# A change to a kernel

A Trainium2 kernel in raw Bass. Each change is traced through the code before it is run; then its result is given, and at the end why.

## The inputs

From the reference program:

~~~python
D_MODEL = 1024
BATCH = 1
SEQ = 256
DEPTH = 1
CHUNK = 64
N_META = 16
HEAD_DIM = 64
Q_BLOCK = 128
POOL_WINDOWS = (2, 4, 8, 16)
N_POOL_GROUPS = 4
POOL_WIDTH = D_MODEL // 4
POOL_GROUP = POOL_WIDTH // N_POOL_GROUPS
FOX_HEADS = (3 * D_MODEL // 8) // HEAD_DIM
FOX_WIDTH = FOX_HEADS * HEAD_DIM
SB_HEADS = (3 * D_MODEL // 8) // HEAD_DIM
SB_WIDTH = SB_HEADS * HEAD_DIM
MIX_WIDTH = POOL_WIDTH + FOX_WIDTH + SB_WIDTH
IN_WIDTH = POOL_WIDTH + 3 * FOX_WIDTH + FOX_HEADS + 3 * SB_WIDTH
IN_SPLITS = (
    POOL_WIDTH,
    POOL_WIDTH + FOX_WIDTH,
    POOL_WIDTH + 2 * FOX_WIDTH,
    POOL_WIDTH + 3 * FOX_WIDTH,
    POOL_WIDTH + 3 * FOX_WIDTH + FOX_HEADS,
    POOL_WIDTH + 3 * FOX_WIDTH + FOX_HEADS + SB_WIDTH,
    POOL_WIDTH + 3 * FOX_WIDTH + FOX_HEADS + 2 * SB_WIDTH,
)
D_FF = ((8 * D_MODEL // 3 + 255) // 256) * 256
EPS = 1e-6
MIX_WIDTH_2 = D_MODEL
CONV_WIDTH = MIX_WIDTH_2 // 2
CONV_GROUPS = 8
CONV_K = 3
MLSTM_HEADS = 4
CHUNK_2 = 128
def setup_inputs(seed=0):
    out = dict(first_inputs(seed))
    for name, value in second_inputs(seed + 1).items():
        if name != "x":
            out[name + "_2"] = value
    return out
def setup_inputs(seed=0):
    import zlib
    import numpy as np
    out = dict(_drawn_inputs(seed))
    spreads = {}
    factors = {'conv_b_2': 5.061, 'gate_i_bias_2': 8.0, 'mlstm_norm_2': 3.255, 'norm_ffn2_post_2': 3.669}
    for name, (base, spread) in spreads.items():
        noise = np.random.default_rng([zlib.crc32(name.encode()), seed]).standard_normal(out[name].shape)
        drawn = base * np.exp(spread * noise) if base else spread * noise
        out[name] = __import__('jax').numpy.asarray(drawn.astype(out[name].dtype))
    for name, factor in factors.items():
        out[name] = (out[name] * factor).astype(out[name].dtype)
    return out
~~~

## The kernel

This version passes the check below. Parts that the changes do not touch are left out, as marked.

~~~python
from contextlib import ExitStack
import numpy as np
import concourse.bass as bass
from concourse import mybir
F32 = mybir.dt.float32
F32R = mybir.dt.float32r
ALU = mybir.AluOpType
ACT = mybir.ActivationFunctionType
AX_X = mybir.AxisListType.X
P = 128
D = 1024
KT = D // P
META = 16
SEQ = 256
TOK = META + SEQ
TT = SEQ // P
FF = 2816
GROUPS = FF // 256
UNIT = 2048
SLOTS = 3
EPS = 1e-6
NEG = -1e30
HD = 64
HEADS = 6
PAIRS = HEADS // 2
ATT = HEADS * HD
POOL = 256
ZC = 416
BLK = [(0, 256, 0), (256, 144, 112), (400, 16, 240)]
MH = 4
DV = 128
CONV = 512
N_IN, N_OUT, N_FFN, N_MIX = 10, 4, 3 * GROUPS, 12
U_IN = 0
U_OUT = U_IN + N_IN
U_FFN = [U_OUT + N_OUT, U_OUT + N_OUT + N_FFN, 0]
U_MIX = U_FFN[1] + N_FFN
U_MIXOUT = U_MIX + N_MIX
U_FFN[2] = U_MIXOUT + N_OUT
UNITS = U_FFN[2] + N_FFN
FOX0, FL0, SB0 = POOL, POOL + 3 * ATT, POOL + 3 * ATT + HEADS
IN_KIND = [("u", 0, 0), ("u", 0, 1)] + [(what, s, j) for s in range(2) for j in range(PAIRS)
                                        for what in ("qvk" if (s, j) == (1, 2) else "qkv")]
IN_TILES = [P * j if what == "u" else (FOX0, SB0)[s] + "qkv".index(what) * ATT + P * j for what, s, j in IN_KIND]
MIX_TILES = ([1536 + P * i for i in range(2)] + [1792 + P * i for i in range(2)]
             + [2048 + P * i for i in range(4)] + [2560 + P * i for i in range(4)]
             + [base + P * i for half in (0, 2) for i, base in
                ((half, 512), (half, 1024), (half + 1, 512), (half + 1, 1024), (half, 0), (half + 1, 0))])
MIX_KIND = ["q", "k", "v", "v", "o", "o", "ch", "ch", "b", "ch", "ch", "b"]
MIXOUT_ORDER = [4, 0, 1, 5, 2, 3, 6, 7]
V_NORM = {}
# ... lines 52 to 57 left out
NVEC = _at
W_FL, W_GATE, W_POOL = 0, 8 * HEADS, 8 * HEADS + 8 * 16
NSMALL = W_POOL + 2 * 64
C_AT = {}
# ... lines 62 to 66 left out
NCONST = _at
ONES = 144
C_EXACT = C_AT["neg_after"][0]
# ... lines 70 to 73 left out
    def put(name, value):
        at, n = C_AT[name]
        value = np.asarray(value, np.float32)
        c[:value.shape[0], at:at + n] = value.reshape(value.shape[0], n)
# ... lines 78 to 87 left out
    put("pick", (p[:, :, None] < HD) & (p[:, :, None] % 32 == np.arange(HEADS)[None, :, None] + np.zeros((1, 1, P))))
    return c
def schedule_first():
    slots = [("proj", i) for i in range(len(IN_TILES))] + [("out", i) for i in range(KT)]
    after = {s: [] for s in range(len(slots))}
    after[1].append(("gates", 0))
    after[3].append(("gates_turn", 0))
    after[4].append(("decay", 0))
    after[7].append(("pool", 0))
    for n, s in enumerate((5, 8, 11, 14, 17, 19)):
        after[s].append(("values", n))
    for j in range(PAIRS):
        after[(11, 13, 15)[j]].append(("fox_norm", j))
        after[(19, 22, 24)[j]].append(("sb_norm", j))
    for h in range(HEADS):
        s = (6, 7, 8, 9, 11, 12)[h]
        after[s].append(("fox_score", h))
        after[s + 1].append(("fox_turn", h))
        after[s + 2].append(("fox_apply", h))
        after[(14, 15, 17, 18, 20, 21)[h]].append(("sb_score", h))
        after[(15, 16, 18, 19, 21, 22)[h]].append(("sb_later", h))
        after[(16, 17, 19, 20, 22, 23)[h]].append(("sb_apply", h))
    rank = {"gates": 0, "gates_turn": 0, "decay": 0, "values": 0, "pool": 5, "fox_norm": 1, "sb_norm": 1, "fox_apply": 2,
            "sb_apply": 2, "fox_turn": 3, "sb_later": 3, "fox_score": 4, "sb_score": 4}
    return [st for s, slot in enumerate(slots)
            for st in [slot] + sorted(after[s], key=lambda e: rank[e[0]])]
def schedule_second():
    slots = [("munit", n) for n in range(N_MIX)] + [("mout", n) for n in range(N_OUT)]
    after = {s: [] for s in range(len(slots))}
    after[0].append(("mgates", 0))
    after[1].append(("mgates_turn", 0))
    after[2].append(("mdecay", 0))
    for v in range(2):
        after[3 + v].append(("mvalues", v))
    for h in range(MH):
        after[(7, 9, 12, 13)[h]].append(("ml_norm", h))
        after[6 + 2 * h].append(("ml_apply", h))
        after[5 + 2 * h].append(("ml_turn", h))
        after[3 + 2 * h].append(("ml_score", h))
        after[3 + 2 * h].append(("ml_weigh", h))
    return [st for s, slot in enumerate(slots)
            for st in [slot] + sorted(after[s], key=lambda e: e[0] in ("ml_score", "ml_weigh"))]
DIRECTION = {(0, 1): (0, 0, 256), (0, 0): (0, 256, 128), (1, 1): (128, 0, 128), (1, 0): (0, 128, 256)}
UNIT_BANK = [n % 2 for n in range(N_MIX - 1)] + [6]
ML_BANK = [7, 7, 7, 4]
ML_TURN = [3, 3, 3, 5]
CHANNEL = {6: 0, 7: 1, 9: 2, 10: 3}
FIRST = schedule_first()
SECOND = schedule_second()
ARENA = 12700
LAST = [U_FFN[0] - 1, U_FFN[1] - 1, U_MIX - 1, U_FFN[2] - 1, UNITS - 1]
HALVES = [(tt, h) for tt in range(TT) for h in range(2)]
X_PER = [4, 8, 4, 4, 4]
R_PER = [2, 4, 4, 4, 2]
X_BEFORE = [sum(X_PER[:i]) for i in range(6)]
R_BEFORE = [3 + sum(R_PER[:i]) for i in range(6)]
ACT_ORDER = [("sum", 0, 0), ("sum", 0, 1), ("root", 0, 0), ("sum", 1, 0), ("sum", 1, 1), ("root", 1, 0),
             ("x", 0, 0), ("x", 0, 1), ("root", 0, 1), ("x", 1, 0), ("x", 1, 1), ("root", 1, 1)]
DVE_ORDER = [("sum", 0, 0), ("sum", 0, 1), ("x", 0, 0), ("x", 0, 1), ("sum", 1, 0), ("sum", 1, 1),
             ("x", 1, 0), ("x", 1, 1), ("diag", 0, 0), ("diag", 1, 0)]
ADD_ORDER = [("sum", 0, 0), ("sum", 0, 1), ("sum", 1, 0), ("x", 0, 0), ("sum", 1, 1), ("x", 0, 1),
             ("x", 1, 0), ("x", 1, 1), ("diag", 0, 0), ("diag", 1, 0)]
def act_order(p):
    return {0: [e for e in ACT_ORDER if e[0] == "x" or (e[0] == "root" and e[2] == 1)],
            4: [e for e in ACT_ORDER if e[0] == "sum" or (e[0] == "root" and e[2] == 0)]}.get(p, ACT_ORDER)
def dve_order(p):
    return {0: [e for e in DVE_ORDER if e[0] != "sum"], 1: ADD_ORDER, 4: [e for e in DVE_ORDER if e[0] != "diag"]}.get(p, DVE_ORDER)
def x_at(p, what, tt, h):
    return [e for e in dve_order(p) if e[0] == "x" or (p == 1 and e[0] == "sum")].index((what, tt, h)) + 1
def root_at(p, tt, which):
    return [e for e in act_order(p) if e[0] == "root"].index(("root", tt, which)) + 1
Y_AT, SQ_AT = {}, {}
for _k, _i in FIRST + SECOND:
    if _k in ("fox_norm", "sb_norm", "ml_norm"):
        Y_AT[(_k, _i)] = len(Y_AT)
        SQ_AT[(_k, _i)] = len(SQ_AT)
    if _k == "pool":
        Y_AT[("pool", 0)] = len(Y_AT)
        Y_AT[("pool", 1)] = len(Y_AT)
    if _k == "munit" and MIX_KIND[_i] == "b":
        for _c in ((0, 1) if _i == 8 else (2, 3)):
            Y_AT[("conv", _c)] = len(Y_AT)
BANK3 = [st for st in FIRST if st[0] in ("values", "fox_turn")]
U_TILES, V_TILE = (0, 1), [IN_KIND.index(("v", s, j)) for s in range(2) for j in range(PAIRS)]
K_TILE = [[IN_KIND.index(("k", s, j)) for j in range(PAIRS)] for s in range(2)]
def build_blocks(nc, x_in, meta_in, wstream, ident_in, vecs_in, small_in, const_in, rows_in, out):
    with ExitStack() as ctx:
        def sb(name, shape, dt=F32):
            return ctx.enter_context(nc.sbuf_tensor(name, shape, dt))
        def sem(name):
            return ctx.enter_context(nc.semaphore(name))
        ps = ctx.enter_context(nc.psum_tensor("ps", [P, 8, 512], F32))
        raw = [sb(f"raw{s}", [P, UNIT]) for s in range(SLOTS)]
        whi = [sb(f"whi{s}", [P, UNIT], F32R) for s in range(SLOTS)]
        wlo = [sb(f"wlo{s}", [P, UNIT], F32R) for s in range(SLOTS)]
        xa = sb("xa", [P, KT, 2 * TOK], F32R)
        ya = sb("ya", [P, KT, 2 * SEQ], F32R)
        x = sb("x", [P, TT, D])
        gain_row = sb("gain_row", [P, D])
        xg = sb("xg", [P, TT, D])
        squared = sb("squared", [P, 2, 512])
        diag = sb("diag", [P, TT, P])
        vecs = sb("vecs", [P, NVEC])
        small = sb("small", [P, NSMALL])
        small_hi = sb("small_hi", [P, W_POOL], F32R)
        small_lo = sb("small_lo", [P, W_POOL], F32R)
        ident = sb("ident", [P, P])
        const = sb("const", [P, NCONST])
        exact = sb("exact", [P, NCONST - C_EXACT], F32R)
        ident_r = sb("ident_r", [P, P], F32R)
        eps = sb("eps", [P, 1])
        stat = sb("stat", [P, 40])
        hhi = sb("hhi", [P, 2, 256], F32R)
        hlo = sb("hlo", [P, 2, 256], F32R)
        arena = sb("arena", [P, ARENA])
        def carve(at, *dims):
            n = int(np.prod(dims))
            ap = arena[:, at[0]:at[0] + n]
            at[0] += n
            assert at[0] <= ARENA
            if len(dims) == 2:
                ap = ap.rearrange("p (a b) -> p a b", a=dims[0])
            if len(dims) == 3:
                ap = ap.rearrange("p (a b c) -> p a b c", a=dims[0], b=dims[1])
            return ap
# ... lines 213 to 227 left out
        sb_l = carve(at, ZC)
        sb_s = carve(at, ZC)
        sb_a = carve(at, 2, ZC)
        uT = carve(at, 2, TOK)
        fz = carve(at, TOK)[0:HEADS, :]
        fl = carve(at, TOK)[0:HEADS, :]
        fneg = carve(at, 3, P)
        fstat = carve(at, HEADS, 6)
        wa = carve(pool_at, 2, TOK)
        wb = carve(pool_at, 2, TOK)
        pd = carve(pool_at, 2, SEQ)
        at = [0]
        mq = carve(at, 2, SEQ)
        mk = carve(at, 2, SEQ)
        mvT = carve(at, MH, SEQ)
        mv = carve(at, TT, MH * DV)
        msig = carve(at, MH, SEQ)
        mlog = carve(at, 2, SEQ)
        mc = carve(at, SEQ)
        mu = carve(at, SEQ + 2)
        mtap = carve(at, 2, SEQ)
        mw = carve(at, 2, SEQ)
        mz = carve(at, SEQ)[0:16, :]
        mf = carve(at, SEQ)[0:16, :]
        gneg = carve(at, TT, 2, P)
        gin = carve(at, TT, 2, P)
        negb = carve(at, TT, 2, MH)
        dm = carve(at, TT, 3 * P)
        pw = carve(at, TT, SEQ)
        pv = carve(at, TT, P)
        pt = carve(at, 2, SEQ)
        mstat = carve(at, MH, 24)
        arow = sb("arow", [P, 2 * SEQ], F32R)
        crow = arow[:, 0:TOK]
        ysq = sb("ysq", [P, 2, SEQ])
        yrs = sb("yrs", [P, SEQ])
        ytmp = sb("ytmp", [P, SEQ])
        def two(bank):
            return ps[:, bank, :].rearrange("p (a b) -> p a b", a=2)
        def cst(name, *dims):
            col, n = C_AT[name]
            ap = const[:, col:col + n]
            return ap.rearrange("p (a b) -> p a b", a=dims[0]) if dims else ap
        upto, since, ones = cst("upto"), cst("from"), cst("upto")[:, ONES:ONES + P]
        since_strip = const[:, C_AT["upto"][0] + ONES:C_AT["from"][0] + P]
        def exactly(name):
            col, n = C_AT[name]
            return exact[:, col - C_EXACT:col - C_EXACT + n]
        pick = exactly("pick").rearrange("p (a b) -> p a b", a=HEADS)
        neg_after, neg_before = exactly("neg_after"), exactly("neg_before")
        def vec(name, i=0, n=1):
            return vecs[:, V_NORM[name] + i:V_NORM[name] + i + n]
        landed = [sem(f"unit_landed{s}") for s in range(SLOTS)]
        hi_ready = sem("unit_hi_ready")
        lo_ready = sem("unit_lo_ready")
        unit_used = sem("unit_used")
        x_landed = [sem(f"x_landed{tt}") for tt in range(TT)]
        meta_landed = sem("meta_landed")
        vecs_landed = sem("vecs_landed")
        small_landed = sem("small_landed")
        const_landed = sem("const_landed")
        gain_landed = sem("gain_landed")
        ident_landed = sem("ident_landed")
        eps_set = sem("eps_set")
        meta_squared = sem("meta_squared")
        diag_ready = sem("diag_ready")
        sums_squared = sem("sums_squared")
        xg_ready = sem("xg_ready")
        sums_done = sem("sums_done")
        exact_ready = sem("exact_ready")
        act_step = sem("act_step")
        dve_step = sem("dve_step")
        small_hi_ready = sem("small_hi_ready")
        small_lo_ready = sem("small_lo_ready")
        x_written = sem("x_written")
        root_ready = sem("root_ready")
        norm_turned = sem("norm_turned")
        xa_hi_ready = sem("xa_hi_ready")
        xa_ready = sem("xa_ready")
        even_full = sem("even_full")
        even_taken = sem("even_taken")
        odd_taken = sem("odd_taken")
        values_turned = sem("values_turned")
        values_taken = sem("values_taken")
        half_ready = sem("first_half_unit_ready")
        gates_turned = sem("gates_turned")
        gates_back = sem("gates_token_major")
        gates_done = sem("gates_done")
        gate_abs = sem("gate_abs")
        gate_ln = sem("gate_ln")
        logf_ready = sem("logf_ready")
        decay_done = sem("decay_done")
        decay_row = sem("decay_row")
        fox_scored = sem("fox_scored")
        fox_max = sem("fox_max")
        fox_exp = sem("fox_exp")
        fox_soft = sem("fox_soft")
        fox_turned = sem("fox_turned")
        fox_wide = sem("fox_wide_taken")
        fox_narrow = sem("fox_narrow_taken")
        fox_applied = sem("fox_applied")
        sb_scored = sem("sb_scored")
        sb_ln = sem("sb_ln")
        sb_plus = sem("sb_softplus_ready")
        sb_summed = sem("sb_summed")
        sb_arg = sem("sb_arg")
        sb_weights = sem("sb_weights")
        sb_applied = sem("sb_applied")
        pool_diff = sem("pool_diff")
        pool_mixed = sem("pool_mixed")
        sq_ready = sem("squares_ready")
        sq_summed = sem("squares_summed")
        yrs_ready = sem("yrs_ready")
        y_tmp = sem("y_out_of_psum")
        y_ready = sem("y_ready")
        m_taken = [sem(f"munit_taken{b}") for b in range(2)]
        c_ready = sem("c_ready")
        tap_ready = sem("first_tap_ready")
        mu_ready = sem("mu_ready")
        tap_product = sem("tap_product")
        tap_sum = sem("tap_sum")
        conv_ready = sem("conv_ready")
        o_log = sem("o_log")
        sig_ready = sem("sigmoid_ready")
        pick_ready = sem("row_parts_ready")
        mval_turned = sem("mvalues_turned")
        mval_taken = sem("mvalues_taken")
        ml_scored = sem("ml_scored")
        ml_max = sem("ml_max")
        ml_exp = sem("ml_exp")
        ml_low = sem("ml_floor_ready")
        ml_floor = sem("ml_floor_exp")
        ml_mixed = sem("ml_mixed")
        ml_turned = sem("ml_turned")
        ml_turn_taken = sem("ml_turn_taken")
        ml_applied = sem("ml_applied")
        silu_done = sem("silu_done")
        h_done = sem("h_done")
        hhi_done = sem("h_hi_done")
        hlo_done = sem("h_lo_done")
        stored = sem("stored")
        def half(buf, tt, h):
            return buf[:, tt, h * 512:(h + 1) * 512]
        def wait_sums(engine, p, tt, h):
            b = 2 * tt + h
            if b < 3:
                engine.wait_ge(sums_done, 3 * p + b + 1)
            else:
                engine.wait_ge(unit_used, LAST[p] + 1)
        def wait_taken(engine, n):
            if MIX_KIND[n] == "b":
                engine.wait_ge(y_tmp, Y_AT[("conv", 1 if n == 8 else 3)] + 1)
            elif MIX_KIND[n] == "ch":
                engine.wait_ge(mu_ready, CHANNEL[n] + 1)
            else:
                engine.wait_ge(m_taken[n % 2], n // 2 + 1)
        def in_place(what, s, j):
            if what == "k":
                return kT[s][:, j, 0:TOK]
            return {"u": uT, "q": qT[s], "v": vT}[what][:, j, :]
        def wait_tiles(engine, i):
            engine.wait_ge(even_taken, i // 2 + 1)
            if i:
                engine.wait_ge(odd_taken, (i + 1) // 2)
        def turn_bank(k, kt):
            return ((6, 7, 4, 5) if k == 2 else (6, 7, 0, 1))[kt // 2]
        block = ctx.enter_context(nc.Block())
        @block.sync
        def _(sp):
            for tt in range(TT):
                sp.dma_start(x[:, tt, :], x_in[tt * P:(tt + 1) * P, :]).then_inc(x_landed[tt], 16)
            sp.dma_start(ident[:], ident_in).then_inc(ident_landed, 16)
            sp.dma_start(xm, meta_in).then_inc(meta_landed, 16)
            sp.dma_start(vecs[:], vecs_in).then_inc(vecs_landed, 16)
            sp.dma_start(raw[0][:], wstream[0]).then_inc(landed[0], 16)
            sp.dma_start(small[:], small_in).then_inc(small_landed, 16)
            sp.dma_start(raw[1][:], wstream[1]).then_inc(landed[1], 16)
            sp.dma_start(const[:], const_in).then_inc(const_landed, 16)
            sp.dma_start(raw[2][:], wstream[2]).then_inc(landed[2], 16)
            with sp.Fori(1, UNITS // SLOTS) as turn:
                for s in range(SLOTS):
                    sp.wait_ge(lo_ready, turn * SLOTS + (s + 1 - SLOTS))
                    sp.dma_start(raw[s][:], wstream[bass.ds(turn * SLOTS + s, 1)].rearrange(
                        "o p n -> (o p) n")).then_inc(landed[s], 16)
            for n, (tt, h) in enumerate(HALVES):
                sp.wait_ge(x_written, X_BEFORE[4] + x_at(4, "x", tt, h))
                sp.dma_start(out[tt * P:(tt + 1) * P, h * 512:(h + 1) * 512], half(x, tt, h)).then_inc(stored, 16)
            sp.wait_ge(stored, 16 * len(HALVES))
        @block.gpsimd
        def _(pool):
            for n in range(4):
                if n == 0:
                    pool.wait_ge(unit_used, 1)
                elif n == 1:
                    pool.wait_ge(x_written, X_BEFORE[2])
                else:
                    pool.wait_ge(xg_ready, 4 * (n - 1))
                pool.dma_start(gain_row[:], rows_in[n:n + 1, :].partition_broadcast(P)).then_inc(gain_landed, 16)
                if n == 2:
                    for c in range(4):
                        pool.wait_ge(tap_ready, c + 1)
                        if c:
                            pool.wait_ge(conv_ready, c)
                        for tap in (1, 2):
                            nc.gpsimd.tensor_scalar(mtap[:, tap - 1, :], mu[:, tap:tap + SEQ], vec("conv_w", 4 * tap + c), None,
                                                    ALU.mult).then_inc(tap_product, 1)
                        pool.wait_ge(tap_product, 2 * c + 2)
                        nc.gpsimd.tensor_tensor(mtap[:, 0, :], mtap[:, 0, :], mtap[:, 1, :], ALU.add).then_inc(tap_sum, 1)
                        pool.wait_ge(tap_sum, c + 1)
                        nc.gpsimd.tensor_tensor(mw[:, c % 2, :], mw[:, c % 2, :], mtap[:, 0, :], ALU.add).then_inc(conv_ready, 1)
        @block.scalar
        def _(act):
            chain = [0]
            def link(ins):
                chain[0] += 1
                ins.then_inc(act_step, 1)
                act.wait_ge(act_step, chain[0])
            def split(n, slot, turn):
                act.wait_ge(landed[slot], turn * 16 + 16)
                if not isinstance(n, int) or n >= SLOTS:
                    act.wait_ge(unit_used, n - (SLOTS - 1))
                nc.scalar.activation(whi[slot][:], raw[slot][:], ACT.Copy).then_inc(hi_ready, 1)
            def split_ahead(n):
                if n + 2 < UNITS:
                    split(n + 2, (n + 2) % SLOTS, (n + 2) // SLOTS)
            def half_mean(c, n):
                link(nc.scalar.activation(stat[:, c + 4:c + 5], stat[:, c:c + 1], ACT.Identity, bias=eps[:], scale=1.0 / n))
            def square(src, n, which, tt, h, in_psum=None):
                c = 12 * which + tt
                ins = nc.scalar.activation(squared[:, h, :], src, ACT.Square, accum_out=stat[:, c + 2 * h:c + 2 * h + 1])
                if in_psum is None:
                    chain[0] += 1
                    ins.then_inc(act_step, 1)
                else:
                    ins.then_inc(sums_squared, 1)
                    act.wait_ge(sums_squared, in_psum)
                    if h == 0:
                        half_mean(c, n)
                if in_psum is None and h == 1:
                    act.wait_ge(act_step, chain[0] - 1)
                    half_mean(c, n)
            def root(which, tt):
                c = 12 * which + tt
                link(nc.scalar.activation(stat[:, c + 6:c + 7], stat[:, c + 2:c + 3], ACT.Ln, bias=stat[:, c + 4:c + 5],
                                          scale=1.0 / D))
                nc.scalar.activation(stat[:, c + 8:c + 9], stat[:, c + 6:c + 7], ACT.Exp, scale=-0.5).then_inc(root_ready, 1)
            def meet(p):
                for what, tt, h in act_order(p):
                    if what == "root":
                        root(h, tt)
                        continue
                    if what == "sum" and p >= 2:
                        wait_sums(act, p, tt, h)
                        src = ps[:, 2 * tt + h, :]
                    else:
                        act.wait_ge(x_written, X_BEFORE[p] + x_at(p, what, tt, h))
                        src = half(x, tt, h)
                    square(src, D, int(what == "x"), tt, h,
                           4 * (p - 2) + 2 * tt + h + 1 if what == "sum" and p >= 2 else None)
            def norm(k, gain):
                for kt in range(KT):
                    act.wait_ge(norm_turned, KT + 4 * k + kt // 2 + 1)
                    nc.scalar.activation(xa[:, kt, 0:SEQ], ps[:, turn_bank(k, kt), (kt % 2) * SEQ:(kt % 2 + 1) * SEQ],
                                         ACT.Copy, scale=vec(gain, kt)).then_inc(xa_hi_ready, 1)
                if k != 2:
                    nc.scalar.preload_act_table_set("silu_and_others")
            def squares(key, bank):
                nc.scalar.activation(ysq[:, key[1] % 2, :], ps[:, bank, 0:SEQ], ACT.Square).then_inc(sq_ready, 1)
            def roots(key, bank, width):
                act.wait_ge(sq_summed, SQ_AT[key] + 1)
                if SQ_AT[key]:
                    act.wait_ge(y_tmp, Y_AT[[k for k in SQ_AT if SQ_AT[k] == SQ_AT[key] - 1][0]] + 1)
                link(nc.scalar.activation(yrs[:], ps[:, bank, SEQ:2 * SEQ], ACT.Ln, bias=eps[:], scale=1.0 / width))
                nc.scalar.activation(yrs[:], yrs[:], ACT.Exp, scale=-0.5).then_inc(yrs_ready, 1)
            nc.scalar.preload_act_table_set("natural_log_exp_and_others")
            act.wait_ge(eps_set, 1)
            for tt in range(TT):
                act.wait_ge(x_landed[tt], 16)
                for h in range(2):
                    square(half(x, tt, h), D, 1, tt, h)
                root(1, tt)
            act.wait_ge(meta_squared, 1)
            link(nc.scalar.activation(stat[0:META, 31:32], stat[0:META, 30:31], ACT.Ln, bias=eps[0:META, :], scale=1.0 / D))
            nc.scalar.activation(stat[0:META, 32:33], stat[0:META, 31:32], ACT.Exp, scale=-0.5).then_inc(root_ready, 1)
            act.wait_ge(vecs_landed, 16)
            for kt in range(KT):
                act.wait_ge(norm_turned, kt + 1)
                nc.scalar.activation(xa[:, kt, 0:TOK], ps[:, kt, 0:TOK], ACT.Copy,
                                     scale=vec("norm1", kt)).then_inc(xa_hi_ready, 1)
            split(1, 1, 0)
            act.wait_ge(small_landed, 16)
            nc.scalar.activation(small_hi[:], small[:, 0:W_POOL], ACT.Copy).then_inc(small_hi_ready, 1)
            for kind, i in FIRST:
                b45 = 4 + i % 2
                if kind in ("proj", "out") and i % 2 == 0:
                    split_ahead((U_IN if kind == "proj" else U_OUT) + i // 2)
                if kind == "proj" and i % 2 == 0:
                    act.wait_ge(even_full, i // 2 + 1)
                    what, s, j = IN_KIND[i]
                    skip = META if what == "q" else 0
                    dst = in_place(what, s, j)
                    nc.scalar.activation(dst, ps[:, 0, skip:TOK], ACT.Copy,
                                         scale=HD ** -0.5 if what == "q" else 1.0).then_inc(even_taken, 1)
                if kind == "proj" and i == 2:
                    act.wait_ge(const_landed, 16)
                    nc.scalar.activation(exact[:], const[:, C_EXACT:NCONST], ACT.Copy)
                    nc.scalar.activation(ident_r[:], ident[:], ACT.Copy).then_inc(exact_ready, 1)
                if kind == "gates":
                    act.wait_ge(gate_abs, 1)
                    link(nc.scalar.activation(fl, fl, ACT.Exp))
                    nc.scalar.activation(fl, fl, ACT.Ln, bias=1.0).then_inc(gate_ln, 1)
                if kind == "values":
                    act.wait_ge(values_turned, i + 1)
                    c = slice(i % 3 * P, (i % 3 + 1) * P)
                    nc.scalar.activation(vn[i // 3][:, 0:2, c],
                                         ps[:, 3, 0:2 * P].rearrange("p (a b) -> p a b", a=2), ACT.Copy)
                    nc.scalar.activation(vn[i // 3][0:META, 2, c], ps[0:META, 3, 2 * P:3 * P], ACT.Copy).then_inc(values_taken, 1)
                if kind == "fox_score":
                    act.wait_ge(fox_max, i + 1)
                    link(nc.scalar.activation(soft[:, i % 2, 0:144], ps[:, b45, 0:144], ACT.Exp,
                                              bias=fstat[:, i, 0:1], accum_out=fstat[:, i, 2:3]))
                    nc.scalar.activation(soft[:, i % 2, 144:ZC], ps[:, b45, 144:ZC], ACT.Exp,
                                         bias=fstat[:, i, 1:2], accum_out=fstat[:, i, 3:4]).then_inc(fox_exp, 1)
                if kind == "fox_turn":
                    act.wait_ge(fox_turned, 2 * i + 1)
                    if i >= 2:
                        act.wait_ge(fox_applied, i - 1)
                    nc.scalar.activation(turned[:, i % 2, 0:384], ps[:, 2, 0:384], ACT.Copy).then_inc(fox_wide, 1)
                if kind in ("fox_apply", "sb_apply") and i % 2:
                    act.wait_ge(fox_applied if kind == "fox_apply" else sb_applied, i + 1)
                    squares((kind, i // 2), 6 + i // 2 % 2)
                if kind in ("fox_norm", "sb_norm"):
                    roots((kind, i), 6 + i % 2, HD)
                if kind == "sb_score":
                    act.wait_ge(sb_scored, i + 1)
                    if i:
# ... lines 564 to 570 left out
            def ffn(f):
                base, unit0 = f * GROUPS, U_FFN[f]
                def gate(g, unit):
                    act.wait_ge(unit_used, unit + 1)
                    if not isinstance(g, int) or base + g:
                        act.wait_ge(h_done, g + base)
                    nc.scalar.activation(silu, two(4), ACT.Silu).then_inc(silu_done, 1)
                def hidden_hi(g, down_before, last=False):
                    act.wait_ge(h_done, g + (base + 1))
                    if down_before is not None and not last:
                        act.wait_ge(unit_used, down_before + 1)
                    nc.scalar.activation(ya[:, 0:2, 0:SEQ] if last else hhi[:], hact, ACT.Copy).then_inc(hhi_done, 1)
# ... lines 583 to 586 left out
                def group(g, last=False):
                    for j in range(3):
                        n = g * 3 + (unit0 - 1 + j)
                        c = unit0 + 1 + j
                        if last and j == 2:
                            hidden_hi(g, n, True)
                        if isinstance(g, int):
# ... lines 594 to 596 left out
                        if j == 0:
                            gate(g, n)
                        if j == 2 and not last:
                            hidden_hi(g, n)
                with act.Fori(1, GROUPS - 1) as g:
# ... lines 602 to 613 left out
            for kind, i in SECOND:
                if kind in ("munit", "mout"):
                    split_ahead((U_MIX if kind == "munit" else U_MIXOUT) + i)
                if kind == "munit":
# ... lines 618 to 620 left out
                    if what == "k":
                        nc.scalar.activation(mk, two(1), ACT.Copy).then_inc(m_taken[1], 1)
                    if what == "v" and i == 2:
                        nc.scalar.activation(mvT[:, 0:2, :], two(0), ACT.Copy).then_inc(m_taken[0], 1)
                    if what == "o":
# ... lines 626 to 673 left out
        def _(dve):
            chain = [0]
            def link(ins):
                chain[0] += 1
                ins.then_inc(dve_step, 1)
                dve.wait_ge(dve_step, chain[0])
            def split(n, slot):
                if not isinstance(n, int) or n:
                    dve.wait_ge(hi_ready, n)
                nc.vector.tensor_tensor(wlo[slot][:], raw[slot][:], whi[slot][:].bitcast(F32),
                                        ALU.subtract).then_inc(lo_ready, 1)
            def split_ahead(n):
                if n + 2 < UNITS:
                    split(n + 2, (n + 2) % SLOTS)
            def norm(k, gain):
                for kt in range(KT):
                    dve.wait_ge(xa_hi_ready, KT * (k + 1) + 2 * (kt // 2) + 2)
                    nc.vector.scalar_tensor_tensor(
                        xa[:, kt, SEQ:2 * SEQ], ps[:, turn_bank(k, kt), (kt % 2) * SEQ:(kt % 2 + 1) * SEQ], vec(gain, kt),
                        xa[:, kt, 0:SEQ].bitcast(F32), ALU.mult, ALU.subtract).then_inc(xa_ready, 1)
            def y_split(key, tile):
                dve.wait_ge(y_tmp, Y_AT[key] + 1)
                link(nc.vector.tensor_copy(ya[:, tile, 0:SEQ], ytmp[:]))
                nc.vector.tensor_tensor(ya[:, tile, SEQ:2 * SEQ], ytmp[:], ya[:, tile, 0:SEQ].bitcast(F32),
                                        ALU.subtract).then_inc(y_ready, 1)
            def row_parts(dst, bank, n):
                link(nc.vector.tensor_copy(dst, ps[:, bank, 0:n]))
                nc.vector.tensor_tensor(dst[32:HD, :], ps[32:HD, bank, 0:n], dst[32:HD, :].bitcast(F32),
                                        ALU.subtract).then_inc(pick_ready, 1)
            def ytmp_free(key):
                if Y_AT[key]:
                    dve.wait_ge(y_ready, Y_AT[key])
            def scaled(key, bank, gain):
                dve.wait_ge(yrs_ready, SQ_AT[key] + 1)
                ytmp_free(key)
                return nc.vector.scalar_tensor_tensor(ytmp[:], ps[:, bank, 0:SEQ], gain, yrs[:],
                                                      ALU.mult, ALU.mult)
# ... lines 711 to 714 left out
            def diagonal(tt):
                dve.wait_ge(root_ready, tt + 1)
                nc.vector.tensor_scalar(diag[:, tt, :], ident[:], stat[:, 20 + tt:21 + tt], None, ALU.mult).then_inc(diag_ready, 1)
            diagonal(0)
            dve.wait_ge(meta_landed, 16)
# ... lines 720 to 726 left out
            def rest_of_first(a):
                part = lambda w: w.rearrange("p (k a n) -> p k a n", k=KT, a=2)[:, :, a, :]
                return nc.vector.tensor_tensor(part(wlo[0][:]), part(raw[0][:]), part(whi[0][:].bitcast(F32)), ALU.subtract)
# ... lines 730 to 741 left out
            for kind, i in FIRST:
                b45 = 4 + i % 2
                if kind == "proj" and i == 2:
                    dve.wait_ge(gate_ln, 1)
                    nc.vector.scalar_tensor_tensor(fz, fz, 0.0, fl, ALU.min, ALU.subtract).then_inc(logf_ready, 1)
                if kind in ("proj", "out") and i % 2 == 0 and (kind, i) != ("out", KT - 2):
                    split_ahead((U_IN if kind == "proj" else U_OUT) + i // 2)
                if kind == "gates":
# ... lines 750 to 760 left out
                if kind == "decay":
                    dve.wait_ge(decay_done, 1)
                    row_parts(crow, 2, TOK)
                if kind == "proj" and i % 2:
                    dve.wait_ge(unit_used, U_IN + i // 2 + 1)
                    what, s, j = IN_KIND[i]
# ... lines 767 to 787 left out
                if kind in ("fox_norm", "sb_norm"):
                    scaled((kind, i), 6 + i % 2, vec("fox_gain" if kind == "fox_norm" else "sb_gain", i)).then_inc(y_tmp, 1)
                    y_split((kind, i), (2 if kind == "fox_norm" else 5) + i)
                if kind == "proj" and i == 4:
                    wait_tiles(dve, 1)
                    link(nc.vector.tensor_tensor(wa[:, :, 1:], uT[:, :, 1:], uT[:, :, :TOK - 1], ALU.add))
# ... lines 794 to 821 left out
            def meet(p):
# ... lines 823 to 825 left out
                for what, tt, h in dve_order(p):
                    bank, gain = ps[:, 2 * tt + h, :], gain_row[:, h * 512:(h + 1) * 512]
                    if what == "diag":
                        dve.wait_ge(root_ready, R_BEFORE[p] + root_at(p, tt, 1))
                        nc.vector.tensor_scalar(diag[:, tt, :], ident[:], stat[:, 20 + tt:21 + tt], None,
                                                ALU.mult).then_inc(diag_ready, 1)
                    elif p == 0 or (p == 1 and what == "sum"):
                        wait_sums(dve, p, tt, h)
                        nc.vector.tensor_tensor(half(x, tt, h), half(x, tt, h), bank, ALU.add).then_inc(x_written, 1)
                    elif what == "sum":
                        dve.wait_ge(sums_squared, 4 * (p - 2) + 2 * tt + h + 1)
                        nc.vector.scalar_tensor_tensor(half(xg, tt, h), bank, weight, gain, ALU.mult,
                                                       ALU.mult).then_inc(xg_ready, 1)
                    else:
                        dve.wait_ge(root_ready, R_BEFORE[p] + root_at(p, tt, 0))
                        if p == 1:
                            ins = nc.vector.scalar_tensor_tensor(half(x, tt, h), half(x, tt, h), stat[:, 8 + tt:9 + tt], gain,
                                                                 ALU.mult, ALU.mult)
                        else:
                            dve.wait_ge(xg_ready, 4 * (p - 2) + 2 * tt + h + 1)
                            ins = nc.vector.scalar_tensor_tensor(half(x, tt, h), half(xg, tt, h), stat[:, 8 + tt:9 + tt],
                                                                 half(x, tt, h), ALU.mult, ALU.add)
                        ins.then_inc(x_written, 1)
                split_ahead(LAST[p])
            def ffn(f):
                base, unit0 = f * GROUPS, U_FFN[f]
                def up(g, unit):
                    dve.wait_ge(unit_used, unit + 1)
                    dve.wait_ge(silu_done, g + (base + 1))
                    if not isinstance(g, int) or base + g:
                        dve.wait_ge(hlo_done, g + base)
                    nc.vector.tensor_tensor(hact, two(5), silu, ALU.mult).then_inc(h_done, 1)
                def hidden_lo(g, last=False):
                    hi, lo = (ya[:, 0:2, 0:SEQ], ya[:, 0:2, SEQ:2 * SEQ]) if last else (hhi[:], hlo[:])
                    dve.wait_ge(hhi_done, g + (base + 1))
                    nc.vector.tensor_tensor(lo, hact, hi.bitcast(F32), ALU.subtract).then_inc(hlo_done, 1)
# ... lines 862 to 865 left out
                def group(g, last=False):
                    for j in range(3):
                        n = g * 3 + (unit0 - 1 + j)
                        if last and j == 2:
                            hidden_lo(g, True)
                        if isinstance(g, int):
# ... lines 872 to 874 left out
                        if j == 1:
                            up(g, n)
                        if j == 2 and not last:
                            hidden_lo(g)
                with dve.Fori(1, GROUPS - 1) as g:
# ... lines 880 to 893 left out
            for kind, i in SECOND:
                if kind == "munit" and i == 1:
                    dve.wait_ge(gate_ln, 2)
                    nc.vector.scalar_tensor_tensor(mf, mz, 0.0, mf, ALU.min, ALU.subtract).then_inc(logf_ready, 1)
                if kind in ("munit", "mout") and (kind, i) != ("mout", N_OUT - 1):
                    split_ahead((U_MIX if kind == "munit" else U_MIXOUT) + i)
                if kind == "mgates_turn":
# ... lines 901 to 908 left out
                if kind == "munit":
                    what, bank = MIX_KIND[i], UNIT_BANK[i]
                    if what == "q":
                        dve.wait_ge(unit_used, U_MIX + i + 1)
                        nc.vector.tensor_copy(mq, two(bank)).then_inc(m_taken[bank], 1)
                    if what == "v" and i == 3:
                        dve.wait_ge(unit_used, U_MIX + i + 1)
                        nc.vector.tensor_copy(mvT[:, 2:4, :], two(bank)).then_inc(m_taken[bank], 1)
# ... lines 917 to 987 left out
        def _(pe):
            def mm(o, lhsT, rhs, start, stop):
                return nc.tensor.matmul(o, lhsT, rhs, start=start, stop=stop, skip_group_check=True)
            def norm(k):
                for tt in range(TT):
                    pe.wait_ge(diag_ready, 3 + TT * k + tt + 1)
                    for kt in range(KT):
                        c = (kt % 2) * SEQ + tt * P
                        ins = mm(ps[:, turn_bank(k, kt), c:c + P], x[:, tt, kt * P:(kt + 1) * P], diag[:, tt, :], True, True)
                        if tt == TT - 1 and kt % 2:
                            ins.then_inc(norm_turned, 1)
            def columns_tile(o, slot, a, n, first_wait=None, skip=0):
                for kt in range(KT):
                    if first_wait is not None:
                        pe.wait_ge(xa_ready, first_wait + kt + 1)
                    w = slice(kt * 256 + a * P, kt * 256 + (a + 1) * P)
                    mm(o, whi[slot][:, w], xa[:, kt, skip:n], kt == 0, False)
                    mm(o, whi[slot][:, w], xa[:, kt, n + skip:2 * n], False, False)
                    ins = mm(o, wlo[slot][:, w], xa[:, kt, skip:n], False, kt == KT - 1)
                return ins
            def rows_tile(slot, a, act_hi, act_lo, first, last):
                for tt in range(TT):
                    t = slice(tt * P, (tt + 1) * P)
                    for half in range(2):
                        o = ps[:, 2 * tt + half, :]
                        w = slice(a * D + half * 512, a * D + (half + 1) * 512)
                        mm(o, act_hi[:, t], whi[slot][:, w], first, False)
                        mm(o, act_hi[:, t], wlo[slot][:, w], False, False)
                        ins = mm(o, act_lo[:, t], whi[slot][:, w], False, last)
                return ins
            def rows_last_unit(slot, acts, first):
                for b, (tt, h) in enumerate(HALVES):
                    for a, (act_hi, act_lo) in enumerate(acts):
                        t, w = slice(tt * P, (tt + 1) * P), slice(a * D + h * 512, a * D + (h + 1) * 512)
                        o = ps[:, b, :]
                        mm(o, act_hi[:, t], wlo[slot][:, w], False, False)
                        mm(o, act_lo[:, t], whi[slot][:, w], False, False)
                        ins = mm(o, act_hi[:, t], whi[slot][:, w], False, a == 1)
                    ins.then_inc(unit_used if b == 3 else sums_done, 1)
            def small_product(o, n, col, width):
                for kt in range(KT):
                    w = slice(col + kt * width, col + (kt + 1) * width)
                    mm(o, small_hi[:, w], xa[:, kt, 0:n], kt == 0, False)
                    mm(o, small_hi[:, w], xa[:, kt, n:2 * n], False, False)
                    ins = mm(o, small_lo[:, w], xa[:, kt, 0:n], False, kt == KT - 1)
                return ins
            def turn_first(tt, kt):
                return mm(ps[:, kt, META + tt * P:META + (tt + 1) * P], x[:, tt, kt * P:(kt + 1) * P], diag[:, tt, :], True, True)
            pe.wait_ge(diag_ready, 1)
            for kt in range(KT):
# ... lines 1038 to 1042 left out
            for kind, i in FIRST:
# ... lines 1044 to 1070 left out
                if kind == "decay":
# ... lines 1072 to 1075 left out
                    ins.then_inc(decay_done, 1)
                if kind in ("values", "fox_turn") and BANK3.index((kind, i)):
                    before, m = BANK3[BANK3.index((kind, i)) - 1]
                    if before == "values":
# ... lines 1080 to 1111 left out
                if kind == "fox_apply":
                    pe.wait_ge(values_taken, j + 1)
                    pe.wait_ge(fox_wide, i + 1)
                    pe.wait_ge(fox_narrow, i + 1)
                    if j and i % 2 == 0:
                        pe.wait_ge(y_tmp, Y_AT[(None, ("pool", 1), ("fox_norm", 0))[j]] + 1)
                    tu = turned[:, i % 2, :]
# ... lines 1119 to 1125 left out
                if kind == "pool":
                    pe.wait_ge(pool_diff, 1)
                    for tile in range(2):
                        for half in (slice(0, HD), slice(HD, P)):
                            ins = mm(ps[half, 7, tile * SEQ:(tile + 1) * SEQ],
                                     small[half, W_POOL + tile * HD:W_POOL + (tile + 1) * HD], pd[half, tile, :], True, True)
                    ins.then_inc(pool_mixed, 1)
                if kind == "sb_score":
# ... lines 1134 to 1178 left out
            def ffn(f):
                base, unit0 = f * GROUPS, U_FFN[f]
                def two_tiles(unit, slot, bank, first_wait=None):
                    pe.wait_ge(lo_ready, unit + 1)
                    columns_tile(ps[:, bank, 0:SEQ], slot, 0, SEQ, first_wait)
                    columns_tile(ps[:, bank, SEQ:2 * SEQ], slot, 1, SEQ).then_inc(unit_used, 1)
                def gate(g, unit, slot, first_wait=None):
                    if not isinstance(g, int) or g:
                        pe.wait_ge(silu_done, g + base)
                    two_tiles(unit, slot, 4, first_wait)
                def up(g, unit, slot):
                    if not isinstance(g, int) or g:
                        pe.wait_ge(h_done, g + base)
                    two_tiles(unit, slot, 5)
                def down(g, unit, slot, first, last):
                    pe.wait_ge(lo_ready, unit + 1)
                    pe.wait_ge(hlo_done, g + (base + 1))
                    for a in range(2):
                        ins = rows_tile(slot, a, hhi[:, a, :], hlo[:, a, :], first and a == 0, last and a == 1)
                    ins.then_inc(unit_used, 1)
                gate(0, unit0, unit0 % SLOTS, KT * (f + 1) if f < 2 else KT * 4)
                up(0, unit0 + 1, (unit0 + 1) % SLOTS)
                def group(g, first):
                    n = g * 3 + (unit0 - 1)
                    gate(g, n, (unit0 + 2) % SLOTS)
                    up(g, n + 1, unit0 % SLOTS)
                    down(g - 1, n + 2, (unit0 + 1) % SLOTS, first, False)
# ... lines 1206 to 1217 left out
            for kind, i in SECOND:
# ... lines 1219 to 1301 left out
                if kind == "mout":
# ... lines 1303 to 1313 left out
                    for a in range(2):
                        pe.wait_ge(y_ready, KT + 2 * i + a + 1)
                        ins = rows_tile(n % SLOTS, a, *parts[a], i == 0 and a == 0, False)
                    ins.then_inc(unit_used, 1)
            norm(3)
            ffn(2)
def columns_units(tiles):
    w = np.stack([t.reshape(KT, P, P) for t in tiles]).reshape(-1, 2, KT, P, P)
    return w.transpose(0, 3, 2, 1, 4).reshape(-1, P, UNIT)
def rows_units(w, order=None):
    t = w.reshape(-1, P, D)
    if order is not None:
        t = t[order]
    return t.reshape(-1, 2, P, D).transpose(0, 2, 1, 3).reshape(-1, P, UNIT)
def ffn_units(gate, up, down):
    cut = lambda w: columns_units([w[:, c:c + P] for c in range(0, FF, P)])
    g, u, d = cut(gate), cut(up), rows_units(down)
    order = [g[0], u[0]]
    for n in range(1, GROUPS):
        order += [g[n], u[n], d[n - 1]]
    return np.stack(order + [d[GROUPS - 1]])
def kernel(**inputs):
# ... lines 1336 to 1360 left out
    rows = np.stack([a["final_norm"], a["norm_ffn1_post_2"][0], a["norm_mix_post_2"][0], a["norm_ffn2_post_2"][0]])
    arrays = {"x_in": a["x"][0], "meta_in": a["meta_tokens"], "wstream": stream, "ident_in": np.eye(P, dtype=np.float32),
              "vecs_in": vecs,
              "small_in": small, "const_in": constants(), "rows_in": rows}
    arrays = {k: np.ascontiguousarray(v) for k, v in arrays.items()}
    nc = bacc.Bacc("TRN2", target_bir_lowering=False, num_devices=1)
    args = [nc.dram_tensor(k, v.shape, F32, kind="ExternalInput").ap() for k, v in arrays.items()]
    args.append(nc.dram_tensor("out", (SEQ, D), F32, kind="ExternalOutput").ap())
# ... lines 1369 to 1372 left out
~~~

## The check

Each version is built for the chip and then run in the instruction-level simulator with its race detector on. The run must end, and the outputs must be finite and agree with the reference within bounds. A version can fail by a data race, a semaphore race, a deadlock, NaN or inf, wrong values, a read of memory that it has not written, or a refusal by the build. The simulator fills memory that was never written with NaN and refuses most reads of bytes that still belong to an earlier tile.

## Change 1, to the kernel above

~~~diff
--- before.py
+++ after.py
@@ -141,12 +141,12 @@
 R_PER = [2, 4, 4, 4, 2]
 X_BEFORE = [sum(X_PER[:i]) for i in range(6)]
 R_BEFORE = [3 + sum(R_PER[:i]) for i in range(6)]
-ACT_ORDER = [("sum", 0, 0), ("sum", 0, 1), ("root", 0, 0), ("sum", 1, 0), ("sum", 1, 1), ("root", 1, 0),
-             ("x", 0, 0), ("x", 0, 1), ("root", 0, 1), ("x", 1, 0), ("x", 1, 1), ("root", 1, 1)]
+ACT_ORDER = [("sum", 0, 0), ("sum", 0, 1), ("root", 0, 0), ("sum", 1, 0), ("x", 0, 0), ("sum", 1, 1), ("root", 1, 0),
+             ("x", 0, 1), ("root", 0, 1), ("x", 1, 0), ("x", 1, 1), ("root", 1, 1)]
 DVE_ORDER = [("sum", 0, 0), ("sum", 0, 1), ("x", 0, 0), ("x", 0, 1), ("sum", 1, 0), ("sum", 1, 1),
-             ("x", 1, 0), ("x", 1, 1), ("diag", 0, 0), ("diag", 1, 0)]
+             ("x", 1, 0), ("diag", 0, 0), ("x", 1, 1), ("diag", 1, 0)]
 ADD_ORDER = [("sum", 0, 0), ("sum", 0, 1), ("sum", 1, 0), ("x", 0, 0), ("sum", 1, 1), ("x", 0, 1),
-             ("x", 1, 0), ("x", 1, 1), ("diag", 0, 0), ("diag", 1, 0)]
+             ("x", 1, 0), ("diag", 0, 0), ("x", 1, 1), ("diag", 1, 0)]
 def act_order(p):
     return {0: [e for e in ACT_ORDER if e[0] == "x" or (e[0] == "root" and e[2] == 1)],
             4: [e for e in ACT_ORDER if e[0] == "sum" or (e[0] == "root" and e[2] == 0)]}.get(p, ACT_ORDER)
@@ -395,7 +395,8 @@
         @block.sync
         def _(sp):
             for tt in range(TT):
-                sp.dma_start(x[:, tt, :], x_in[tt * P:(tt + 1) * P, :]).then_inc(x_landed[tt], 16)
+                for h in range(2):
+                    sp.dma_start(half(x, tt, h), x_in[tt * P:(tt + 1) * P, h * 512:(h + 1) * 512]).then_inc(x_landed[tt], 16)
             sp.dma_start(ident[:], ident_in).then_inc(ident_landed, 16)
             sp.dma_start(xm, meta_in).then_inc(meta_landed, 16)
             sp.dma_start(vecs[:], vecs_in).then_inc(vecs_landed, 16)
@@ -502,8 +503,8 @@
             nc.scalar.preload_act_table_set("natural_log_exp_and_others")
             act.wait_ge(eps_set, 1)
             for tt in range(TT):
-                act.wait_ge(x_landed[tt], 16)
                 for h in range(2):
+                    act.wait_ge(x_landed[tt], 16 * (h + 1))
                     square(half(x, tt, h), D, 1, tt, h)
                 root(1, tt)
             act.wait_ge(meta_squared, 1)
~~~

### Trace

1. The hunks in order.
 - `ACT_ORDER`: `("x", 0, 0)` moves ahead of `("sum", 1, 1)` and `("root", 1, 0)`. This touches the scratch `squared`, `stat` columns, `act_step`, `sums_squared` and the waits on `x_written`.
 - `DVE_ORDER` and `ADD_ORDER`: `("diag", 0, 0)` moves ahead of `("x", 1, 1)`. This touches `diag`, `diag_ready`, `root_ready`, and the moment at which PE may start `norm`.
 - Sync queue: each x load becomes two loads of `[128, 512]`, each with `.then_inc(x_landed[tt], 16)`.
 - Scalar prologue: the single wait for 16 becomes `act.wait_ge(x_landed[tt], 16 * (h + 1))` inside the loop over `h`.

2. `ACT_ORDER`, possible cycle at p = 1. The vector engine follows `ADD_ORDER`: sum00, sum01, sum10, x00, sum11, x01, x10, diag0, x11, diag1. `x_at(1, ...)` therefore gives 1, 2, 3, 4, 5, 6, 7, 8 for the non-diagonal entries, unchanged because `diag` is filtered out. ACT waits on x00 = 4, and the vector engine produces it after `root_ready` reaches `R_BEFORE[1] + 1`, which ACT's root(0,0) supplies before its sum(1,0). ACT's next wait, sum11 = 5, comes after x00 on the vector engine too. No cycle here.

3. The same at p = 2 and 3. ACT's sum entries take banks through `wait_sums`, and the vector engine's `dve.wait_ge(sums_squared, 4 * (p - 2) + 2 * tt + h + 1)` follows. At p = 2 the vector engine goes sum00 (1), sum01 (2), x00 (needs root(0,0)), x01, sum10 (3), sum11 (4). ACT does sum10 and then waits for x00, the first `x_written` of the phase. The vector engine reaches x00 without sum11. The `x` entry leaves `sums_squared` alone, so the in-PSUM numbers 1 to 4 keep their order. For p = 0 and p = 4 the filters remove one side, leaving the old sequence of ACT entries.

4. Does the interleaved x00 break the count in `square`? At p = 1, sum(1,0) makes the chain k+1, x(0,0) k+2, sum(1,1) k+3. Then `act.wait_ge(act_step, chain[0] - 1)` waits for k+2, which covers sum(1,0), so `half_mean(1, D)` reads a finished `stat[:, 1:2]`. Later x(0,1) waits for its own chain minus one, well past x(0,0). The columns are `12 * which + tt`: 1 and 3 for sum(1,*), 12 and 14 for x(0,*). They are disjoint.

5. The scratch is less tidy. At p = 1, sum(1,0) and x(0,0) both write `squared[:, 0, :]`, now with no wait between them on sum(1,0)'s completion: the intervening wait is on x_written 4, which the vector engine reaches without that square. Formerly `half_mean` with its `link` stood between any two writers of one half. The values in `squared` are never read in the printed lines, so the numbers cannot suffer. The Trainium skill ("PSUM — Partial Sum Buffer") calls ScalarE's queue strict FIFO, but that speaks of the queue and does not settle in so many words whether two overlapping writes are ordered. This remains a possible write-after-write complaint, at phase 1.

6. `diag` ahead of x(1,1): does `root_ready` still arrive? `root_at(p, 0, 1)` counts roots in `act_order`: root(0,0) 1, root(1,0) 2, root(0,1) 3, root(1,1) 4. The third needs ACT's x(0,1), sum(1,1) and root(1,0). By the time of the diagonal the vector engine has finished sum00 to sum11, x00, x01 and x10, so ACT's root(0,1) depends on nothing behind the diagonal. At p = 0, `root_at` is 1 and needs only x00 and x01. Both are earlier on the vector engine. The order diag0, diag1 stays, so PE's `diag_ready` counts keep their meaning.

7. PE may now start tt = 0 of `norm` while the vector engine still performs x(1,1). PE reads `x[:, 0, :]` and `diag[:, 0, :]` there. The pending operation writes `half(x, 1, 1)`, which is other bytes. `turn_bank` gives 6, 7, 0, 1, or 6, 7, 4, 5 for k = 2. At p = 0, x(1,1) reads bank 3, outside both lists. Banks 0 and 1 were read by x00 and x01, earlier on the vector engine than the diagonal's increment; in later phases ACT's reads of banks 0 and 1 precede root(0,0), hence root(0,1). No bank meets itself.

8. The load hunk. `half(x, tt, h)` is `x[:, tt, h*512:(h+1)*512]`, and the source columns match. `half` is defined before the block. All 128 partitions are covered, so all bytes of `x` are written once.

9. Who increments `x_landed[0]`? Trip tt = 0, h = 0 issues a load with +16, and h = 1 issues another with +16, at once, with no wait on the sync queue between them. Both are in flight together. ACT's first wait is for 16, its second for 32. Can 16 be met other than by the first load? The Trainium skill ("DMA: Bandwidth & Descriptors") states that each participating engine posts its own +1 and that two DMAs in flight sharing a semaphore can satisfy a wait before the first has landed. With 128 partitions k is 16 for each load, so ten +1s from the first and six from the second already make 16. The same page denies FIFO completion for one issuing engine. So the first `square(half(x, 0, 0), ...)` may read columns 0 to 511 while part of them has not landed.

10. Is there any other order that protects it? ACT's only waits before that are `eps_set` and the wait itself. Neither concerns the first load separately. The second wait, for 32, is sound, since only both loads together reach it. The same defect recurs for tt = 1 with `x_landed[1]`. By contrast `stored` also takes four loads' worth of increments, but its only wait is the total, 64; and the weight stream gives each slot its own `landed[s]`, refilled only after `lo_ready`.

11. Later users of `x`: PE's `turn_first` follows `diag_ready`, which follows `root_ready`, which follows the wait for 32. These are fine. Whether left-out vector lines wait on `x_landed` cannot be seen and does not alter step 9.

12. Weighing. The reordered phases neither deadlock nor shift a count. The shared `squared` half at phase 1 is a possible secondary complaint, met much later. The intermediate wait at 16 on a semaphore fed by two unordered loads stands at the very start of ACT's program, exists on every schedule, and is a wait that different increments can meet. The unlanded read is its consequence. The forecast is that the race detector reports a semaphore race on `x_landed[0]`.

Verdict before the run: it fails with a semaphore race (chance of passing: 8 in 100).

### Result

The version failed with a semaphore race.

~~~text
SemaphoreRace: Activation (I-154) waits for semaphore $106 x_landed0 >= 16, which can be met by SP (I-52) (incremented it to 16) and also by SP (I-53) (incremented it to 32): on hardware the wait may pass after either.
~~~

## Trying a fix

Step 9 found it: Activation I-154 waits for x_landed0 >= 16, which the loads I-52 and I-53 on SP can both supply. One semaphore per half is needed; tt = 1 likewise. Step 5's unordered writes to `squared[:, 0, :]` get a wait as a precaution.

~~~diff
--- before.py
+++ after.py
@@ -282,5 +282,5 @@
         lo_ready = sem("unit_lo_ready")
         unit_used = sem("unit_used")
-        x_landed = [sem(f"x_landed{tt}") for tt in range(TT)]
+        x_landed = [[sem(f"x_landed{tt}_{h}") for h in range(2)] for tt in range(TT)]
         meta_landed = sem("meta_landed")
         vecs_landed = sem("vecs_landed")
@@ -397,5 +397,5 @@
             for tt in range(TT):
                 for h in range(2):
-                    sp.dma_start(half(x, tt, h), x_in[tt * P:(tt + 1) * P, h * 512:(h + 1) * 512]).then_inc(x_landed[tt], 16)
+                    sp.dma_start(half(x, tt, h), x_in[tt * P:(tt + 1) * P, h * 512:(h + 1) * 512]).then_inc(x_landed[tt][h], 16)
             sp.dma_start(ident[:], ident_in).then_inc(ident_landed, 16)
             sp.dma_start(xm, meta_in).then_inc(meta_landed, 16)
@@ -456,4 +456,6 @@
             def square(src, n, which, tt, h, in_psum=None):
                 c = 12 * which + tt
+                if in_psum is None and h == 0 and chain[0]:
+                    act.wait_ge(act_step, chain[0])
                 ins = nc.scalar.activation(squared[:, h, :], src, ACT.Square, accum_out=stat[:, c + 2 * h:c + 2 * h + 1])
                 if in_psum is None:
@@ -505,5 +507,5 @@
             for tt in range(TT):
                 for h in range(2):
-                    act.wait_ge(x_landed[tt], 16 * (h + 1))
+                    act.wait_ge(x_landed[tt][h], 16)
                     square(half(x, tt, h), D, 1, tt, h)
                 root(1, tt)
~~~

Each x load now has its own semaphore, so a wait for 16 has one possible source. The extra wait in `square` counts only increments already issued by ACT, so it cannot deadlock, and it separates the two phase 1 writes. Two more semaphores are taken. The remaining risk is a left-out line that indexes `x_landed`, or a fault in the reordered phases that the early message hid; both look small. Chance of passing: 85 in 100.

The patched version passed the check.

The run confirms that each wait on `x_landed[tt][h]` now has one source; the patched version was not run on a chip. The race is cured with both halves still loaded apart. No run tested the added wait in `square` alone, so its need is not proven. It rules out any overlap of x(0,0)'s square with the end of sum(1,0)'s at phase 1; elsewhere, as far as the printed lines show, an earlier wait already covers it.

## Why change 1 failed

The deciding rule is in the message and in the Trainium skill ("DMA: Bandwidth & Descriptors"): two loads in flight on one semaphore both feed a wait for 16, so the wait does not tell which one has landed. An increment that a wait does not count is safe when it is ordered after the wait or after the increments that the wait counts; the second load's increments are ordered after neither.

In the passing kernel a single load per `x_landed[tt]` supplied the only 16, so the wait had one meaning.

A chip could be harmed too: ACT may square bytes of the first half that have not landed.

The trace in hindsight. The forecast was right, and step 9 decided it. Its example of ten plus six increments is one possible split, not a run.

Step 5 is right at p = 1 in "Formerly `half_mean` with its `link` stood between any two writers of one half": the `link` inside `half_mean` waits for the whole count of `act_step`, so it covers both squares before it. For p = 2 and 3 the sentence says too much: there sum(1,1) reads PSUM and is followed by no `half_mean` before x(0,1), the next writer of half 1, and the wait on `sums_squared` orders the two.

Step 7's reason for the later phases is incomplete. At p = 1 ACT's sum entries read `half(x, tt, h)` and no bank, and at p = 1 to 3 the vector engine's `sum` entries read banks 0 and 1 themselves. Those entries stand before `("diag", 0, 0)` in `dve_order(p)`, so the conclusion holds.

Step 5's doubt about `squared[:, 0, :]` stays open as to the failing version, since the message reports only the wait on `x_landed0`. The patched version adds a wait there, `act.wait_ge(act_step, chain[0])`, which orders the two writes, so the run does not tell whether the check would have refused them without it.

To carry over. When one DMA is split into several that share a semaphore, check every wait below the total: with the parts in flight together, an intermediate count does not say which part landed. A part that is awaited alone needs its own semaphore, unless the increments of the other parts are ordered after that wait or after the increments that it counts; a wait for the total of all parts may share one.
